# A change to a kernel

A Trainium2 kernel in raw Bass for eight cores. Each change is traced through the code before it is run; then its result is given, and at the end why.

## The inputs

From the reference program:

~~~python
D_MODEL = 2048
BATCH = 4
SEQ = 2048
DEPTH = 2
DEC_BATCH = 32
DEC_SEQ = 1
PAST_LEN = 16384
MIX_WIDTH = D_MODEL
ATTN_WIDTH = MIX_WIDTH // 2
GM_WIDTH = MIX_WIDTH - ATTN_WIDTH
HEAD_DIM = 64
N_HEADS = ATTN_WIDTH // HEAD_DIM
N_KV_HEADS = N_HEADS // 4
GQA_GROUP = N_HEADS // N_KV_HEADS
WINDOW = 128
ROPE_THETA = 10000.0
CHUNK = 128
GM_HEADS = 8
GM_HD = GM_WIDTH // GM_HEADS
D_FF = 11 * D_MODEL // 4
CONV_W = 3
KV_WIDTH = N_KV_HEADS * HEAD_DIM
IN_COLS = ATTN_WIDTH + 2 * KV_WIDTH + 2 * GM_WIDTH
EPS = 1e-6
NEG = -1e30
def setup_inputs(seed: int = 0) -> dict:
    key = jax.random.key(seed)
    ks = jax.random.split(key, 24)
    nrm = lambda k, shape, s: jax.random.normal(k, shape, dtype=jnp.float32) * s
    D = D_MODEL
    return {
        "x_prompt": nrm(ks[0], (BATCH, SEQ, D), 1.0),
        "x_sample": nrm(ks[1], (DEC_BATCH, DEC_SEQ, D), 1.0),
        "cache_k": nrm(ks[2], (DEPTH, DEC_BATCH, WINDOW, N_KV_HEADS, HEAD_DIM), 1.0),
        "cache_v": nrm(ks[3], (DEPTH, DEC_BATCH, WINDOW, N_KV_HEADS, HEAD_DIM), 1.0),
        "state_conv": nrm(ks[4], (DEPTH, DEC_BATCH, CONV_W - 1, D_FF), 1.0),
        "c_prompt": nrm(ks[5], (BATCH, D), 1.0),
        "c_sample": nrm(ks[6], (DEC_BATCH, D), 1.0),
        "w_ada": nrm(ks[7], (DEPTH, D, 6 * D), 0.3 * D ** -0.5),
        "b_ada": nrm(ks[8], (DEPTH, 6 * D), 0.02),
        "g_norm1": 1.0 + nrm(ks[9], (DEPTH, D), 0.02),
        "g_norm2": 1.0 + nrm(ks[10], (DEPTH, D), 0.02),
        "w_in": nrm(ks[11], (DEPTH, D, IN_COLS), D ** -0.5),
        "gm_gain": 1.0 + nrm(ks[12], (DEPTH, GM_WIDTH), 0.02),
        "gm_ws": nrm(ks[13], (DEPTH, GM_HEADS, CHUNK, CHUNK), CHUNK ** -0.5),
        "gm_bs": 1.0 + nrm(ks[14], (DEPTH, GM_HEADS, CHUNK), 0.02),
        "sinks": nrm(ks[15], (DEPTH, N_HEADS), 1.0),
        "w_out": nrm(ks[16], (DEPTH, MIX_WIDTH, D), MIX_WIDTH ** -0.5),
        "w_gate": nrm(ks[17], (DEPTH, D, D_FF), D ** -0.5),
        "w_up": nrm(ks[18], (DEPTH, D, D_FF), D ** -0.5),
        "conv_w": nrm(ks[19], (DEPTH, CONV_W, D_FF), CONV_W ** -0.5),
        "conv_b": nrm(ks[20], (DEPTH, D_FF), 0.02),
        "w_down": nrm(ks[21], (DEPTH, D_FF, D), D_FF ** -0.5),
        "g_final": 1.0 + nrm(ks[22], (D,), 0.02),
    }
~~~

## The kernel

This version passes the check below. Parts that the changes do not touch are left out, as marked.

~~~python
import contextlib
import numpy as np
import concourse.bass as bass
import concourse.mybir as mybir
from concourse.bass_utils import run_bass_kernel_spmd
F32 = mybir.dt.float32
BF16 = mybir.dt.bfloat16
AF = mybir.ActivationFunctionType
ALU = mybir.AluOpType
AX = mybir.AxisListType
D = 2048
NCH = 16
DFF = 5632
NFF = 44
SG = 4
# ... lines 16 to 19 left out
XW = PC - X0 + SG
PAST = 16384
EPS = 1e-6
NEG = -1e30
# ... lines 24 to 26 left out
AWAY = 3
# ... lines 28 to 80 left out
    def up(self, name, key=None, by=1):
        sem = self.sem(name)
        self.n[name] += by
        self.now[name, key] = self.n[name]
        return sem, by
    def at(self, name, key=None):
        sem = self.sem(name)
        return sem, (self.noted[name, key] if self.noted is not None else 1)
def slab_homes(noted):
    home, before = [], []
    inside = [None] * (NS + 2 * FAR)
    for s, key in enumerate(SLABS):
        l, homes = key[1], range(NS)
        if key in [("gu", 0, 0), ("gu", 1, 0)]:
            inside[NS:NS + FAR] = [s] * FAR
        elif key in [("kv", 0, 0), ("kv", 1, 0)]:
# ... lines 97 to 109 left out
def emit(nc, es, noted):
# ... lines 111 to 135 left out
    x_keep = nc.dram_tensor("x_keep", [128, NCH - AWAY, XW], F32, kind="Internal").ap()
    T = Counts(nc, es, noted)
    up, at = T.up, T.at
# ... lines 139 to 169 left out
    ident, ones, mean = tabb("ident"), tabb("ones"), tabb("mean")
    bank = [es.enter_context(nc.psum_tensor("P%d" % i, [128, 512], F32)) for i in range(8)]
    bankb = [b[:, :].bitcast(BF16) for b in bank]
    turn = [0]
    around = [8]
    busy = [("banks", None)] * 8
    at_bank = {}
    def nxt():
        b = turn[0]
        turn[0] = (b + 1) % around[0]
        return b
    home, before = slab_homes(noted)
# ... lines 182 to 199 left out
    def pe_ada(l, j):
# ... lines 201 to 204 left out
        pe.wait_ge(*at(*busy[b]))
# ... lines 206 to 212 left out
        busy[b] = ("ada_add", (l, j))
# ... lines 214 to 220 left out
    def dve_gain(l, pi):
# ... lines 222 to 224 left out
        dve.scalar_tensor_tensor(out=A5[:, 2 * l + pi, :, :], in0=modT[:, l, off:off + 16, :], scalar=1.0,
                                 in1=tab("g", (2 * pi + l) * 16, (2 * pi + l) * 16 + 16).unsqueeze(2).to_broadcast(
                                     [128, 16, 5]), op0=ALU.add, op1=ALU.mult).then_inc(*up("gain5", (l, pi)))
# ... lines 228 to 246 left out
    def norm_act_square(nm, n, c4, ready):
        a, b = TILES[nm][n]
        for name, key in ready:
            act.wait_ge(*at(name, key))
        old = prior(nm, n, 2 - c4)
        if old:
            act.wait_ge(*at("nrm_mm", old))
        act.activation(out=sq[c4 % 2][:, :, 0:b - a], in_=x_cols(nm, n, c4), func=AF.Square).then_inc(
            *up("nrm_sq", (nm, n, c4)))
    def norm_pe_mean(nm, n, c4):
        a, b = TILES[nm][n]
        if c4 == 0:
            at_bank["nrm", nm, n] = 7
            pe.wait_ge(*at(*busy[7]))
# ... lines 261 to 265 left out
        busy[7] = ("nrm_sqrt", (nm, n))
# ... lines 267 to 271 left out
    def norm_dve_root(nm, n):
        a, b = TILES[nm][n]
        dve.wait_ge(*at("nrm_sqrt", (nm, n)))
        dve.reciprocal(out=rs[n][:, 0:b - a], in_=rs[n][:, 0:b - a]).then_inc(*up("nrm_rs", (nm, n)))
    def norm_dve_step(nm, n, c4, h_free):
# ... lines 277 to 284 left out
        old = prior(nm, n, 2 - c4)
        if old:
            dve.wait_ge(*at("h_act", old))
            if TILES[old[0]][old[1]][1] == PC + SG:
                dve.wait_ge(*at("h_dve", old))
        t = tn[c4 % 2]
        dve.tensor_tensor(out=t[:, :, 0:w], in0=x_cols(nm, n, c4), in1=rs[n][:, 0:w].unsqueeze(1).to_broadcast([128, 4, w]),
                          op=ALU.mult).then_inc(*up("nrm_t", (nm, n, c4)))
        if last:
# ... lines 294 to 297 left out
            dve.tensor_tensor(out=t[:, :, p:w], in0=t[:, :, p:w], in1=A5[:, 2 * l + pi, 4 * c4:4 * c4 + 4, 1:5],
                              op=ALU.mult).then_inc(*up("nrm_ts", (nm, c4)))
# ... lines 300 to 303 left out
    def norm_dve_flag(nm):
        dve.wait_ge(*at("h_act", (nm, 0, 3)))
        dve.tensor_scalar(out=hT[:, :, hc(382):hc(384)], in0=hT[:, :, hc(382):hc(384)], scalar1=tab("flag"),
                          scalar2=None, op0=ALU.mult).then_inc(*up("h_flag", nm))
# ... lines 308 to 358 left out
    def prologue():
# ... lines 360 to 389 left out
        def dve_pair(k):
            ch, last = 2 * k, k == 7
            dve.wait_ge(*at("ada_add", (0, k)))
            dve.scalar_tensor_tensor(out=A5[:, 0, ch:ch + 2, :], in0=modT[:, 0, 16 + ch:18 + ch, :], scalar=1.0,
                                     in1=tab("g", ch, ch + 2).unsqueeze(2).to_broadcast([128, 2, 5]), op0=ALU.add,
                                     op1=ALU.mult).then_inc(*up("gain2", k))
            for n in range(nt):
# ... lines 397 to 404 left out
                src = x0[:, ch:ch + 2, :] if a < X0 else xT[:, ch:ch + 2, xc(a):xc(b)]
                if k == 0:
                    dve.wait_ge(*at("nrm_rs", (nm, n)))
                dve.tensor_tensor(out=t[:, 0:2, 0:w], in0=src, in1=rs[n][:, 0:w].unsqueeze(1).to_broadcast([128, 2, w]),
                                  op=ALU.mult).then_inc(*up("nrm_t", (nm, n, k)))
# ... lines 410 to 412 left out
                ins = dve.tensor_scalar(out=hT[:, ch + 1, hc(a):hc(a) + p], in0=t[:, 1, 0:p], scalar1=A5[:, 0, ch + 1, 0:1],
                                        scalar2=modT[:, 0, ch + 1, 0:1], op0=ALU.mult, op1=ALU.add)
                if end:
                    dve.tensor_tensor(out=t[:, 0:2, p:w], in0=t[:, 0:2, p:w], in1=A5[:, 0, ch:ch + 2, 1:5],
                                      op=ALU.mult).then_inc(*up("nrm_ts", (nm, k)))
# ... lines 418 to 455 left out
        def dve_side():
# ... lines 457 to 459 left out
            dve.tensor_scalar(out=nsk[:, :], in0=tab("sk"), scalar1=-1.0, scalar2=None, op0=ALU.mult).then_inc(*up("nsk", 0))
            dve.tensor_scalar(out=nskr[:, :], in0=tab("skr"), scalar1=-1.0, scalar2=None, op0=ALU.mult).then_inc(
# ... lines 462 to 476 left out
    def mixing_memory(l):
        groups = list(range(LAYER[l]["kb"], 11)) + ["s"]
        NG = len(groups)
        off = [8192 * FAR]
        def mem(name, shape, dt=F32):
            size = int(np.prod(shape[1:])) * (4 if dt == F32 else 2)
            t = place_away("%s_%d" % (name, l), off[0], shape, dt)
            off[0] += -(-size // 32) * 32
            return t
        M = dict(groups=groups, NG=NG, ggf=mem("ggf", [128, 1024]), ggs=mem("ggs", [SG, 1024]), gain=mem("gain_t", [128, 1024]),
                 wraw=mem("wraw", [128, 8, 128]))
        M["rows"] = off[0] // (4 * XW)
        M.update(wm=mem("wm", [128, 8, 128], BF16), junk=mem("junk", [128, 512], BF16), ssq=mem("ssq", [128, NG, 2]),
                 rstd=mem("rstd", [128, NG, 2]), wsd=mem("wsd", [SG, 8, SG], BF16),
                 Gall=mem("Gall", [128, 8, NG, 128], BF16))
        def gelu(ps, n):
            b = groups[n]
            if b == "s":
                return M["ggs"][0:SG, ps * 512:ps * 512 + 512]
            if b == 10:
                return M["ggf"][:, ps * 512:ps * 512 + 512]
            return M["Gall"][:, 4 * ps:4 * ps + 4, n, :]
        M["gelu"] = gelu
        return M
    def attention(l):
        nm = (l, 0)
        L = LAYER[l]
        kb0, qb0, o0 = L["kb"], L["qb"], L["o0"]
        qh = 128 * qb0 - 4
        NK = 11 - kb0
        kvs = list(range(kb0, 11)) + ["small"]
        qs = list(range(qb0, 11)) + ["small"]
        nq = len(qs)
        WX = PC + SG - o0
        offs = [0]
        def mem(name, shape, dt=F32):
            size = int(np.prod(shape[1:])) * (4 if dt == F32 else 2)
            t = place("%s_%d" % (name, l), offs[0], shape, dt)
            offs[0] += -(-size // 32) * 32
            return t
        KT = mem("KT", [128, 2, NK * 128], BF16)
        ksm = mem("ksm", [128, 2, 8], BF16)
        V = mem("V", [128, NK, 128], BF16)
        Vsm = mem("Vsm", [128, 128], BF16)
        kb = [mem("kb%d" % i, [128, 128], BF16) for i in range(2)]
        ta = mem("ta", [128, 512])
        tb = mem("tb", [128, 512])
        cK = mem("cK", [64, 8, 128], BF16)
        cV = mem("cV", [128, 8, 64], BF16)
        hsk = mem("hsk", [128, NCH, 8], BF16)
        hsq = mem("hsq", [128, NCH, 8], BF16)
        Qz = mem("Qz", [64, 2, 160], BF16)
        Qe = mem("Qe", [64, 2, 32], BF16)
        Ps = mem("Ps", [64, 136], BF16)
        PTs = mem("PTs", [128, 64], BF16)
        PTx = mem("PTx", [8, 64], BF16)
# ... lines 533 to 538 stand in the diff
        offs[0], o_end = o_out, offs[0]
        kf, ks_, vf, vs_ = [mem("st_" + c, [128, 128]) for c in ("kf", "ks", "vf", "vs")]
        offs[0] = o_end
        assert offs[0] <= ACTA, offs[0]
        actA = place("actA_%d" % l, ACTA, [128, 8, WX], BF16)
# ... lines 544 to 549 stand in the diff
                return b - 1
            return 10 + l + (1 if kind == "q" else 0)
        def rows(b):
            return 8 if b == "small" else 128
        def pe_kv(p, n):
            s = SLAB["kv", l, p]
            b = kvs[n]
            R = rows(b)
            q = nxt()
            at_bank["kv", p, n] = q
            if p == 0 and b != "small":
                pe_h(nm, tile_of(nm, 128 * b + 128))
            pe.wait_ge(*at(*busy[q]))
            v = slab(s, 16)
            if p == 0 and b == "small":
                pe.wait_ge(*at("h_small", l))
            cols = (lambda c: hsk[:, c, :]) if b == "small" else (lambda c: hT[:, c, hc(128 * b):hc(128 * b + 128)])
# ... lines 567 to 570 left out
            busy[q] = ("v_copy", (l, p, n))
        def pe_ktr(p, n):
            b = kvs[n]
            R = rows(b)
            q = nxt()
            at_bank["ktr", p, n] = q
            pe.wait_ge(*at("k_rope", (l, p, n)))
            pe.wait_ge(*at(*busy[q]))
            for i in range(2):
                for par in range(2):
                    ins = pe.transpose(out=bankb[q][64 * par:64 * par + 64, i * 128:i * 128 + R],
                                       in_=kb[n % 2][0:R, i * 64:(i + 1) * 64], identity=ident[0:R, 0:R])
            ins.then_inc(*up("k_tr", (l, p, n)))
            busy[q] = ("k_T", (l, p, n))
        def pe_q(p, n):
            b = qs[n]
            R = rows(b)
            q = 6 + n % 2
            at_bank["q", p, n] = q
            pe.wait_ge(*at(*busy[q]))
            cols = (lambda c: hsq[:, c, :]) if b == "small" else (lambda c: hT[:, c, hc(128 * b):hc(128 * b + 128)])
            for half in range(2):
# ... lines 593 to 599 left out
                if n == nq - 1:
                    done(s, "q_mm", (l, p, n))
            ins.then_inc(*up("q_mm", (l, p, n)))
            busy[q] = ("q_rope", (l, p, n))
        def pe_qtr(p, n):
            q = nxt()
            at_bank["qtr", p, n] = q
            pe.wait_ge(*at("q_rope", (l, p, n)))
            pe.wait_ge(*at(*busy[q]))
            src = qb[n % 2]
            if qs[n] == "small":
                for i in range(2):
                    for par in range(2):
                        for jj in range(2):
                            h = 4 * i + 2 * jj + par
                            r = i * 32 + par * 16 + jj * 8
                            ins = pe.transpose(out=bankb[q][0:64, r:r + 8], in_=src[0:8, h * 64:(h + 1) * 64],
                                               identity=ident[0:8, 0:8])
            else:
                for c in range(4):
                    ins = pe.transpose(out=bankb[q][:, c * 128:(c + 1) * 128], in_=src[:, c * 128:(c + 1) * 128],
                                       identity=ident)
            ins.then_inc(*up("q_tr", (l, p, n)))
            busy[q] = ("q_Ts" if qs[n] == "small" else "q_T", (l, p, n))
        def pe_scores(p, n):
            pe.wait_ge(*at("q_Ts" if qs[n] == "small" else "q_T", (l, p, n)))
            if qs[n] == "small":
                q = nxt()
                at_bank["s", p, n, 0] = q
                pe.wait_ge(*at("cache_in", (l, p)))
                pe.wait_ge(*at(*busy[q]))
# ... lines 631 to 636 left out
                ins = pe.matmul(bank[q][0:64, 0:136], ident[0:64, 0:64], tabb("smask")[0:64, :], start=False, stop=True)
                ins.then_inc(*up("s_mm", (l, p, n, 1)))
                busy[q] = ("exp", (l, p, n, 1))
                return
            k0 = (qs[n] - 1 - kb0) * 128
            v = 1 if qs[n] == 3 else 0
            for i in range(2):
                two = (nxt(), nxt())
                for par, q in enumerate(two):
                    at_bank["s", p, n, 2 * i + par] = q
                    pe.wait_ge(*at(*busy[q]))
                for jj in range(2):
                    for par, q in enumerate(two):
                        pe.matmul(bank[q][:, jj * 256:jj * 256 + 256], qT[64 * par:64 * par + 64, 2 * i + jj, :],
                                  KT[64 * par:64 * par + 64, i, k0:k0 + 256], start=(jj == 0), stop=False)
                for q in two:
                    ins = pe.matmul(bank[q][:, :].rearrange("p (j n) -> p j n", j=2), ident,
                                    tabb("mask", v * 256, v * 256 + 256).unsqueeze(1).to_broadcast([128, 2, 256]),
                                    start=False, stop=True)
                    busy[q] = ("exp", (l, p, n, i))
                ins.then_inc(*up("s_mm", (l, p, n, i)))
        def pe_ptr(p, n):
            if qs[n] == "small":
                q = nxt()
                at_bank["pt", p, n, 0] = q
                pe.wait_ge(*at("p_norm", (l, p, n, 1)))
                pe.wait_ge(*at(*busy[q]))
                pe.transpose(out=bankb[q][:, 0:64], in_=Ps[:, 0:128], identity=ident[0:64, 0:64])
                pe.transpose(out=bankb[q][0:8, 64:128], in_=Ps[:, 128:136], identity=ident[0:64, 0:64]).then_inc(
                    *up("p_tr", (l, p, n, 1)))
                busy[q] = ("p_T", (l, p, n, 1))
                return
# ... lines 669 to 675 stand in the diff
                        for jj in range(2):
                            k = par * 4 + kc * 2 + jj
                            ins = pe.transpose(out=bankb[q][:, k * 128:(k + 1) * 128],
                                               in_=P[i][:, par * 2 + jj, kc * 128:(kc + 1) * 128], identity=ident)
                ins.then_inc(*up("p_tr", (l, p, n, i)))
                busy[q] = ("p_Td" if i else "p_T", (l, p, n, i))
        def pe_values(p, n):
            q = nxt()
            at_bank["o", p, n] = q
            pe.wait_ge(*at(*busy[q]))
            if qs[n] == "small":
                pe.wait_ge(*at("p_T", (l, p, n, 1)))
                for i in range(2):
                    for par in range(2):
                        o = bank[q][64 * par:64 * par + 64, i * 16:i * 16 + 16].rearrange("p (j t) -> p j t", j=2)
                        r = i * 32 + par * 16
                        a = PTs[:, r:r + 16].rearrange("p (j t) -> p j t", j=2)
                        x = PTx[:, r:r + 16].rearrange("p (j t) -> p j t", j=2)
                        for k in range(4):
                            pe.matmul(o[:, :, 4 + k:5 + k], cV[:, i * 4 + k, :], a[:, :, 4 + k:5 + k], start=True, stop=False)
                            pe.matmul(o[:, :, 4 + k:5 + k], Vsm[0:8, i * 64:(i + 1) * 64], x[:, :, 4 + k:5 + k],
                                      start=False, stop=True)
                        pe.matmul(o[:, :, 0:4], V[:, 0, i * 64:(i + 1) * 64], a[:, :, 0:4], start=True, stop=False)
                        ins = pe.matmul(o[:, :, 0:4], Vsm[0:8, i * 64:(i + 1) * 64], x[:, :, 0:4], start=False, stop=True)
            else:
# ... lines 701 to 713 stand in the diff
            R = SG if b == "s" else 128
            q = nxt()
            at_bank["gv", ps, n] = q
            pe.wait_ge(*at(*busy[q]))
            g0 = hc(PC) if b == "s" else hc(128 * b)
            for half in range(2):
                s = SLAB["gv", l, ps, half]
# ... lines 721 to 726 left out
                if n == NG - 1:
                    done(s, "gv_mm", (l, ps, n))
            ins.then_inc(*up("gv_mm", (l, ps, n)))
            busy[q] = ("gv_gelu", (l, ps, n))
        def pe_side():
            around[0], turn[0] = 6, 0
            for p in range(2):
                pe_slab(SLAB["kv", l, p])
                early = 2 if l and p == 0 else 0
                for t in range(len(kvs) + 1):
                    if early and t == 6:
                        pe_q(p, 0)
                        pe_q(p, 1)
                    if t < len(kvs):
                        pe_kv(p, t)
                    if t >= 1:
# ... lines 743 to 753 stand in the diff
                        pe_gv(p, t - 3)
                    if 0 <= t - 3 < nq:
                        pe_ptr(p, t - 3)
                    if ada and 1 <= t <= 8:
                        pe_ada(0, ada[8 * p + t - 1][2])
                    if 0 <= t - 2 < nq:
                        pe_scores(p, t - 2)
            around[0] = 8
        def act_exp(p, n):
            if qs[n] == "small":
# ... lines 764 to 766 left out
                act.activation(out=Ps[:, :], in_=bank[q][0:64, 0:136], func=AF.Exp, bias=s[0:64, 1, 0:1], scale=0.125,
                               accum_out=s[0:64, 3, 0:1]).then_inc(*up("exp", (l, p, n, 1)))
# ... lines 769 to 771 left out
            for i in range(2):
# ... lines 773 to 776 left out
                elif p:
                    act.wait_ge(*at("p_tr", (l, p - 1, nq - 2, i)))
                for hh in range(4):
                    q = at_bank["s", p, n, 2 * i + hh // 2]
                    ins = act.activation(out=P[i][:, hh, :], in_=bank[q][:, (hh % 2) * 256:(hh % 2) * 256 + 256],
                                         func=AF.Exp, bias=s[:, 1, hh:hh + 1], scale=0.125, accum_out=s[:, 3, hh:hh + 1])
                ins.then_inc(*up("exp", (l, p, n, i)))
                act.wait_ge(*at("sink", (l, p, n, i)))
                act.activation(out=s[:, 4, :], in_=s[:, 2, :], func=AF.Exp).then_inc(*up("e_sink", (l, p, n, i)))
        def act_qT(p, n):
            q = at_bank["qtr", p, n]
            act.wait_ge(*at("q_tr", (l, p, n)))
            if qs[n] == "small":
# ... lines 790 to 792 left out
            act.activation(out=qT[:, :, :].rearrange("p c n -> p (c n)"), in_=bankb[q][:, 0:512], func=AF.Copy).then_inc(
                *up("q_T", (l, p, n)))
        def act_pT(p, n):
            if qs[n] == "small":
                q = at_bank["pt", p, n, 0]
                act.wait_ge(*at("p_tr", (l, p, n, 1)))
                act.activation(out=PTs[:, :], in_=bankb[q][:, 0:64], func=AF.Copy)
                act.activation(out=PTx[:, :], in_=bankb[q][0:8, 64:128], func=AF.Copy).then_inc(*up("p_T", (l, p, n, 1)))
                return
            q = at_bank["pt", p, n, 0]
            act.wait_ge(*at("p_tr", (l, p, n, 0)))
            if n:
                act.wait_ge(*at("pv_mm", (l, p, n - 1)))
            else:
                act.wait_ge(*at("kv_out", (l, p)))
# ... lines 808 to 824 stand in the diff
            b = kvs[n]
            R = rows(b)
            q = at_bank["kv", p, n]
            act.wait_ge(*at("k_rope", (l, p, n)))
            dst = Vsm[0:8, :] if b == "small" else V[:, b - kb0, :]
            if b in (10, "small"):
                f = vf if b == 10 else vs_
                act.activation(out=f[0:R, :], in_=bank[q][0:R, 128:256], func=AF.Copy).then_inc(*up("v_f32", (l, p, n)))
            act.activation(out=dst, in_=bank[q][0:R, 128:256], func=AF.Copy).then_inc(*up("v_copy", (l, p, n)))
        def act_kT(p, n):
            b = kvs[n]
            R = rows(b)
            q = at_bank["ktr", p, n]
            act.wait_ge(*at("k_tr", (l, p, n)))
            dst = ksm[:, :, :] if b == "small" else KT[:, :, (b - kb0) * 128:(b - kb0 + 1) * 128]
            act.activation(out=dst, in_=bankb[q][:, 0:256].rearrange("p (i n) -> p i n", i=2)[:, :, 0:R],
                           func=AF.Copy).then_inc(*up("k_T", (l, p, n)))
        def act_gelu(ps, n):
            R = SG if M["groups"][n] == "s" else 128
            act.wait_ge(*at("gv_mm", (l, ps, n)))
            if l and n == ps == 0:
                act.wait_ge(*at("x_kept", 2))
            src = bank[at_bank["gv", ps, n]][0:R, :]
            if M["groups"][n] not in (10, "s"):
                src = src.rearrange("p (h c) -> p h c", h=4)
            act.activation(out=M["gelu"](ps, n), in_=src, func=AF.Gelu_apprx_tanh).then_inc(*up("gv_gelu", (l, ps, n)))
        def act_side():
            if l:
                act.wait_ge(*at("keep_out", 0))
            for p in range(2):
                if p:
                    act.wait_ge(*at("pv_mm", (l, p - 1, nq - 1)))
                    act.wait_ge(*at("kv_out", (l, p - 1)))
                for t in range(len(kvs) + 1):
                    if t < len(kvs):
# ... lines 860 to 877 stand in the diff
            ns = tab("nsin", ri * 32, ri * 32 + 32)[0:R, :].unsqueeze(1).to_broadcast([R, nh, 32])
            a = ta[0:R, 0:64 * nh]
            b = tb[0:R, 0:64 * nh].rearrange("p (h a f) -> p h a f", h=nh, a=2)
            dve.tensor_tensor(out=a.rearrange("p (g f) -> p g f", f=32), in0=src.rearrange("p (g f) -> p g f", f=32),
                              in1=cb, op=ALU.mult)
            dve.tensor_tensor(out=b[:, :, 0, :], in0=x[:, :, 1, :], in1=ns, op=ALU.mult)
            dve.tensor_tensor(out=b[:, :, 1, :], in0=x[:, :, 0, :], in1=sn, op=ALU.mult).then_inc(*up("rope_t", key))
            dve.wait_ge(*at("rope_t", key))
            return dve.tensor_tensor(out=dst, in0=a, in1=tb[0:R, 0:64 * nh], op=ALU.add)
        def dve_small_h():
            dve.wait_ge(*at("h_act", (nm, len(TILES[nm]) - 1, 3)))
            dve.wait_ge(*at("h_dve", (nm, len(TILES[nm]) - 1, 3)))
            for dst, g in ((hsk, 128 * kb0 - 4), (hsq, qh)):
# ... lines 891 to 893 left out
        def dve_k(p, n):
            b = kvs[n]
            R = rows(b)
# ... lines 897 to 904 left out
            elif p:
                dve.wait_ge(*at("q_rope", (l, p - 1, nq - 1)))
            dst = kb[n % 2][0:R, :]
            if b in (10, "small"):
                f = kf if b == 10 else ks_
                if p:
                    dve.wait_ge(*at("pv_mm", (l, p - 1, nq - 1)))
# ... lines 912 to 919 left out
        def dve_q(p, n):
            b = qs[n]
            R = rows(b)
            q = at_bank["q", p, n]
            dve.wait_ge(*at("q_mm", (l, p, n)))
            if n >= 2:
                dve.wait_ge(*at("q_tr", (l, p, n - 2)))
            elif p:
                dve.wait_ge(*at("q_tr", (l, p - 1, nq - 2 + n)))
            if n:
                dve.wait_ge(*at("q_rope", (l, p, n - 1)))
            else:
# ... lines 932 to 937 stand in the diff
            src = bankb[q][0:64, 0:64].rearrange("p (i r) -> p i r", i=2)
            dve.wait_ge(*at("q_tr", (l, p, n)))
            dve.wait_ge(*at("Qz_zero", l))
            if p:
                dve.wait_ge(*at("s_mm", (l, p - 1, n, 1)))
            dve.tensor_copy(out=Qe[:, :, :], in_=src)
            s4 = bankb[q][0:64, 0:64].rearrange("p (i h t) -> p i h t", i=2, h=4)
# ... lines 945 to 949 left out
        def dve_max(p, n):
            if qs[n] == "small":
# ... lines 952 to 955 left out
                if p:
                    dve.wait_ge(*at("p_norm", (l, p - 1, n, 1)))
# ... lines 958 to 960 left out
                dve.scalar_tensor_tensor(out=s[0:64, 1, 0:1], in0=s[0:64, 0, 0:1], scalar=-0.125,
                                         in1=nskr[0:64, 2 * l + p:2 * l + p + 1], op0=ALU.mult, op1=ALU.min).then_inc(
# ... lines 963 to 967 left out
            for i in range(2):
# ... lines 969 to 972 left out
                if n or p:
                    dve.wait_ge(*at("p_norm", (l, p, n - 1, i) if n else (l, p - 1, nq - 2, i)))
                for par in range(2):
                    q = at_bank["s", p, n, 2 * i + par]
                    ins = dve.tensor_reduce(out=s[:, 0, 2 * par:2 * par + 2],
# ... lines 978 to 980 left out
                dve.scalar_tensor_tensor(out=s[:, 1, :], in0=s[:, 0, :], scalar=-0.125, in1=nsk[:, o:o + 4], op0=ALU.mult,
# ... lines 982 to 985 left out
        def dve_pnorm(p, n):
            for i in (1,) if qs[n] == "small" else range(2):
                small = qs[n] == "small"
                s = st[2] if small else st[i]
                key = (l, p, n, i)
                R, w = (64, 1) if small else (128, 4)
                dve.wait_ge(*at("exp", key))
                dve.wait_ge(*at("e_sink", key))
# ... lines 994 to 1005 stand in the diff
            q = at_bank["pt", p, n, 1]
            dve.wait_ge(*at("p_tr", (l, p, n, 1)))
            if n:
                dve.wait_ge(*at("pv_mm", (l, p, n - 1)))
            else:
                dve.wait_ge(*at("kv_out", (l, p)))
            dve.tensor_copy(out=PT[1][:, :, :].rearrange("p c n -> p (c n)"), in_=bankb[q][:, :]).then_inc(
                *up("p_Td", (l, p, n, 1)))
        def dve_gv(ps, n):
            b = M["groups"][n]
            R = SG if b == "s" else 128
            g = M["gelu"](ps, n)
            flat = b in (10, "s")
            dve.wait_ge(*at("gv_gelu", (l, ps, n)))
            if n == ps == 0:
                dve.memset(M["ssq"][:, :, :], 0.0).then_inc(*up("gv_zero", l))
# ... lines 1022 to 1030 stand in the diff
            dve.memset(Qz[:, :, :], 0.0).then_inc(*up("Qz_zero", l))
            for p in range(2):
                for t in range(len(kvs)):
                    if p == 0 and kvs[t] == "small":
# ... lines 1035 to 1040 stand in the diff
                        dve_q(p, t - 1)
                    if 0 <= t - 3 < nq:
                        dve_pnorm(p, t - 3)
                    if t - 2 == nq - 1:
                        dve_small_q(p)
                    if 0 <= t - 3 < nq:
                        dve_pT(p, t - 3)
                    if ada and 1 <= t <= 8:
                        dve_ada(0, ada[8 * p + t - 1][2])
                    if 0 <= t - 3 < NG:
                        dve_gv(p, t - 3)
        def pool_side():
            for p in range(2):
                for key in [("kv", l, p), ("q", l, p, 0), ("q", l, p, 1), ("gv", l, p, 0), ("gv", l, p, 1)]:
                    pool_slab(SLAB[key])
                if p:
                    pool.wait_ge(*at("pv_mm", (l, p - 1, nq - 1)))
# ... lines 1058 to 1066 left out
        def sp_side():
# ... lines 1068 to 1070 left out
            sp.dma_start(out=M["wraw"][:, :, :].rearrange("p h n -> p (h n)"), in_=wsT_d[l]).then_inc(*up("gm_in", (l, 0), 16))
            sp.dma_start(out=M["gain"][:, :], in_=gain_d[l:l + 1, :].to_broadcast([128, 1024])).then_inc(*up("gm_in", l, 16))
# ... lines 1073 to 1084 left out
        return actA, qs, M
    def dve_into_x(l, gate, m, b, a, z, wait, mark):
# ... lines 1087 to 1089 left out
        ins = dve.scalar_tensor_tensor(out=xT[:, m, xc(a):xc(a) + p], in0=bank[b][:, 0:p],
                                       scalar=modT[:, l, gate + m, 0:1], in1=xT[:, m, xc(a):xc(a) + p], op0=ALU.mult,
# ... lines 1092 to 1095 left out
    def dve_samples(l, gate, wait, key, m0=0, m1=NCH):
        dve.wait_ge(*at(*wait))
        dve.tensor_tensor(out=sacc[:, m0:m1, :], in0=sacc[:, m0:m1, :], in1=modT[:, l, gate + m0:gate + m1, 1:5],
                          op=ALU.mult).then_inc(*up("x_s1", key))
# ... lines 1100 to 1102 left out
    def pe_out(l, kind, act_of, order, tiles, extra):
        seen = []
        o0 = LAYER[l]["o0"]
        for n, (j, ti) in enumerate(order):
            s = SLAB[kind, l, j]
            a, z = tiles[ti]
            if j not in seen:
                pe_slab(s)
                seen.append(j)
            v = slab(s, 8)
            for mi in range(4):
                b = nxt()
                m = 4 * j + mi
                at_bank[kind, m, ti] = b
                pe.wait_ge(*at(*busy[b]))
# ... lines 1118 to 1121 left out
                busy[b] = ("out_add", (l, kind, m, ti))
            done(s, "out_mm", (l, kind, m, ti))
            extra(n)
    def gated_mlp(l, nm2, actA, nq, M):
        L = LAYER[l]
        gb0, qb0, o0 = L["kb"], L["qb"], L["o0"]
        nh = 128 * qb0 - o0
        groups, NG = M["groups"], M["NG"]
# ... lines 1130 to 1134 left out
        wm, gain, ggf, ggs, wraw, ssq, rstd, wsd, Gall = (M[k] for k in ("wm", "gain", "ggf", "ggs", "wraw", "ssq", "rstd",
                                                                       "wsd", "Gall"))
        AHEAD = 3
        rows = AWAY + M["rows"]
# ... lines 1139 to 1143 left out
        def pe_u(h):
# ... lines 1145 to 1148 left out
            for ti, (a, z) in enumerate(tiles):
                q = nxt()
                at_bank["u", h, ti] = q
                pe.wait_ge(*at(*busy[q]))
# ... lines 1153 to 1156 left out
                busy[q] = ("u_gelu", (l, h, ti))
# ... lines 1158 to 1160 left out
        def pe_spatial(h):
            for x, blocks in enumerate(banks_s):
                q = nxt()
                at_bank["sg", h, x] = q
                pe.wait_ge(*at(*busy[q]))
# ... lines 1166 to 1179 left out
        def pe_side():
# ... lines 1181 to 1194 left out
            for p in range(2):
                pe.wait_ge(*at("o_T", (l, p, nq - 1)))
# ... lines 1197 to 1204 left out
        def act_side():
# ... lines 1206 to 1208 left out
            for h in range(8):
                if h == 1:
                    for n in (NG - 1, NG - 2):
                        R = grows(groups[n])
# ... lines 1213 to 1216 left out
                for ti, (a, z) in enumerate(tiles):
                    act.wait_ge(*at("u_mm", (l, h, ti)))
                    if h == ti == 0:
                        act.wait_ge(*at("pv_mm", (l, 1, nq - 1)))
# ... lines 1221 to 1238 left out
        def dve_side():
            dve.wait_ge(*at("gv_ssq", (l, 1, NG - 1)))
            dve.tensor_tensor(out=rstd[:, :, 0], in0=ssq[:, :, 0], in1=ssq[:, :, 1], op=ALU.add).then_inc(*up("gv_sum", l))
            dve.wait_ge(*at("gm_in", l))
            dve.tensor_tensor(out=wm[:, :, :], in0=wraw[:, :, :], in1=tabb("tri").unsqueeze(1).to_broadcast([128, 8, 128]),
                              op=ALU.mult).then_inc(*up("wm", l))
# ... lines 1245 to 1249 left out
            dve.reciprocal(out=rstd[:, :, 1], in_=rstd[:, :, 1]).then_inc(*up("gv_rstd", l))
            dve.wait_ge(*at("gv_rstd", l))
            for n in [NG - 1, NG - 2] + list(range(NG - 2)):
                b = groups[n]
                R = grows(b)
# ... lines 1255 to 1297 left out
        def sp_side():
# ... lines 1299 to 1305 left out
            for m, end, done_by in ((AWAY, rows, None), (rows, NCH, ("sg_mm", (l, 7, 2)))):
                if done_by:
                    sp.wait_ge(*at(*done_by))
                src = x_keep[:, m - AWAY:end - AWAY, xc(o0):XW] if l else x_d[:, m:end, :]
                sp.dma_start(out=xT[:, m:end, xc(o0):XW] if l else xT[:, m:end, :], in_=src).then_inc(
                    *up("x_back%d" % (m > AWAY), l, 16))
        pe_side(), act_side(), dve_side(), pool_side(), sp_side()
    def channel_mlp(l, nm2, nm_next):
        L = LAYER[l]
# ... lines 1315 to 1338 left out
        def pe_down(g, m, ti):
# ... lines 1340 to 1345 left out
            pe.wait_ge(*at(*busy[b]))
# ... lines 1347 to 1354 left out
        def pe_last(m, ti):
# ... lines 1356 to 1358 left out
            pe.wait_ge(*at(*busy[b]))
# ... lines 1360 to 1373 left out
        def pe_gate(fc, ti):
# ... lines 1375 to 1380 left out
            pe.wait_ge(*at(*busy[b]))
# ... lines 1382 to 1386 left out
        def pe_up(fc, ti):
# ... lines 1388 to 1391 left out
            pe.wait_ge(*at(*busy[b]))
# ... lines 1393 to 1424 left out
        def act_tap0(fc, ti):
# ... lines 1426 to 1431 left out
            old = c_before(fc, ti)
            if old:
                act.wait_ge(*at("glu", old))
# ... lines 1435 to 1471 left out
        def dve_glu(fc, ti):
# ... lines 1473 to 1477 left out
            dve.tensor_tensor(out=gT[(fc // 4) % 2][:, fc % 4, fw(a):fw(z)], in0=ring_c(fc, ti)[:, 0:z - a],
                              in1=bank[at_bank["up", fc, ti]][:, 0:z - a], op=ALU.mult).then_inc(*up("glu", (l, fc, ti)))
        def dve_side():
            cw = lambda t: tab("cw", l * 132 + t * 44, l * 132 + t * 44 + 44).unsqueeze(2).to_broadcast([128, NFF, SG])
            dve.wait_ge(*at("state_in", l))
            dve.tensor_tensor(out=pre[:, :, :], in0=st[:, 0, :, :], in1=cw(0), op=ALU.mult).then_inc(*up("pre", (l, 0)))
            dve.tensor_tensor(out=ptmp[:, :, :], in0=st[:, 1, :, :], in1=cw(1), op=ALU.mult).then_inc(*up("pre", (l, 1)))
# ... lines 1485 to 1521 left out
        def final_dve(n, c4):
# ... lines 1523 to 1526 left out
            dve.tensor_tensor(out=v, in0=v, in1=rs[n][:, 0:z - a].unsqueeze(1).to_broadcast([128, 4, z - a]),
                              op=ALU.mult).then_inc(*up("fin_t", (n, c4)))
# ... lines 1529 to 1569 left out
    for l in range(2):
        actA, qs, M = attention(l)
# ... lines 1572 to 1613 left out
def kernel(**inputs):
# ... lines 1615 to 1623 left out
    for s, key in enumerate(SLABS):
# ... lines 1625 to 1648 left out
    jj = np.arange(128)[:, None]; ii = np.arange(128)[None, :]
# ... lines 1650 to 1652 left out
    small = np.full((64, 136), NEG, np.float32)
# ... lines 1654 to 1665 left out
    for ci in range(8):
# ... lines 1667 to 1682 left out
        tb = table.copy()
# ... lines 1684 to 1708 left out
    R = res.results
# ... lines 1710 to 1736 left out
~~~

## The check

Each version is built for the chip and then run in the instruction-level simulator with its race detector on. The run must end, and the outputs must be finite and agree with the reference within bounds. A version can fail by a data race, a semaphore race, a deadlock, NaN or inf, wrong values, a read of memory that it has not written, or a refusal by the build. The simulator fills memory that was never written with NaN and refuses most reads of bytes that still belong to an earlier tile.

## Change 1, to the kernel above

~~~diff
--- before.py
+++ after.py
@@ -533,6 +533,7 @@
         st = [mem("st%d" % i, [128, 7, 4]) for i in range(3)]
         qb = [mem("qb%d" % i, [128, 512], BF16) for i in range(2)]
         qT = mem("qT", [128, 4, 128], BF16)
+        rden = mem("rden", [128, 2, 2, 2])
         P = [mem("Pr%d" % i, [128, 4, 256], BF16) for i in range(2)]
         o_out = offs[0]
         PT = [mem("PT%d" % i, [128, 8, 128], BF16) for i in range(2)]
@@ -544,6 +545,7 @@
         M = mixing_memory(l)
         NG = M["NG"]
         ac = lambda g: g - o0
+        O = M["junk"][:, :].rearrange("p (c r d) -> p c r d", c=4, r=2)
         ada = [("ada", 0, j) for j in range(16, 32)] if l == 0 else []
         def rope_index(kind, b):
             if b != "small":
@@ -669,7 +671,7 @@
             for i in range(2):
                 q = nxt()
                 at_bank["pt", p, n, i] = q
-                pe.wait_ge(*at("p_norm", (l, p, n, i)))
+                pe.wait_ge(*at("exp", (l, p, n, i)))
                 pe.wait_ge(*at(*busy[q]))
                 for par in range(2):
                     for kc in range(2):
@@ -701,13 +703,26 @@
                 pe.wait_ge(*at("p_T", (l, p, n, 0)))
                 pe.wait_ge(*at("p_Td", (l, p, n, 1)))
                 for i in range(2):
-                    for par in range(2):
-                        for kc in range(2):
-                            ins = pe.matmul(bank[q][64 * par:64 * par + 64, i * 256:(i + 1) * 256],
-                                            V[:, qs[n] - 1 - kb0 + kc, i * 64:(i + 1) * 64],
-                                            PT[i][:, par * 4 + kc * 2:par * 4 + kc * 2 + 2, :], start=(kc == 0),
-                                            stop=(kc == 1))
+                    for jj in range(2):
+                        for par in range(2):
+                            o = (2 * i + jj) * 128 + par * 64
+                            for kc in range(2):
+                                ins = pe.matmul(bank[q][:, o:o + 64], PT[i][:, par * 4 + kc * 2 + jj, :],
+                                                V[:, qs[n] - 1 - kb0 + kc, i * 64:(i + 1) * 64], start=(kc == 0),
+                                                stop=(kc == 1))
             ins.then_inc(*up("pv_mm", (l, p, n)))
+            busy[q] = ("o_T" if qs[n] == "small" else "o_norm", (l, p, n))
+        def pe_otr(p, n):
+            if qs[n] == "small":
+                return
+            q = nxt()
+            at_bank["ot", p, n] = q
+            pe.wait_ge(*at("o_norm", (l, p, n)))
+            pe.wait_ge(*at(*busy[q]))
+            for c in range(4):
+                ins = pe.transpose(out=bankb[q][:, c * 128:(c + 1) * 128],
+                                   in_=O[:, c, :, :].rearrange("p r d -> p (r d)"), identity=ident)
+            ins.then_inc(*up("o_tr", (l, p, n)))
             busy[q] = ("o_T", (l, p, n))
         def pe_gv(ps, n):
             b = M["groups"][n]
@@ -743,11 +758,13 @@
                         pe_ktr(p, t - 1)
                 pe.wait_ge(*at("k_T", (l, p, len(kvs) - 1)))
                 pe.wait_ge(*at("v_copy", (l, p, len(kvs) - 1)))
-                for t in range(nq + 4):
+                for t in range(nq + 5):
                     if early <= t < nq:
                         pe_q(p, t)
                     if 0 <= t - 2 < nq:
                         pe_qtr(p, t - 2)
+                    if 0 <= t - 5 < nq:
+                        pe_otr(p, t - 5)
                     if 0 <= t - 4 < nq:
                         pe_values(p, t - 4)
                     if 0 <= t - 3 < NG:
@@ -808,17 +825,18 @@
             act.activation(out=PT[0][:, :, :].rearrange("p c n -> p (c n)"), in_=bankb[q][:, :], func=AF.Copy).then_inc(
                 *up("p_T", (l, p, n, 0)))
         def act_o(p, n):
-            q = at_bank["o", p, n]
             b = qs[n]
-            act.wait_ge(*at("pv_mm", (l, p, n)))
-            src = bank[q][:, 0:512].rearrange("p (c n) -> p c n", c=4)
             if b == "small":
+                q = at_bank["o", p, n]
+                act.wait_ge(*at("pv_mm", (l, p, n)))
                 src = bank[q][:, 0:32].rearrange("p (c n) -> p c n", c=4)
                 h = 128 * qb0 - o0
                 act.activation(out=actA[:, 4 * p:4 * p + 4, 0:h], in_=src[:, :, 4 - h:4], func=AF.Copy)
                 act.activation(out=actA[:, 4 * p:4 * p + 4, ac(PC):ac(PC) + SG], in_=src[:, :, 4:8],
                                func=AF.Copy).then_inc(*up("o_T", (l, p, n)))
             else:
+                act.wait_ge(*at("o_tr", (l, p, n)))
+                src = bankb[at_bank["ot", p, n]][:, 0:512].rearrange("p (c n) -> p c n", c=4)
                 act.activation(out=actA[:, 4 * p:4 * p + 4, ac(128 * b):ac(128 * b) + 128], in_=src,
                                func=AF.Copy).then_inc(*up("o_T", (l, p, n)))
         def act_kv(p, n):
@@ -860,18 +878,23 @@
                         act_kv(p, t)
                     if t >= 1:
                         act_kT(p, t - 1)
-                for t in range(nq + 4):
+                for t in range(nq + 5):
                     if 0 <= t - 3 < nq:
                         act_exp(p, t - 3)
                     if 0 <= t - 2 < nq:
                         act_qT(p, t - 2)
-                    if 0 <= t - 4 < nq:
+                    if 0 <= t - 5 < nq and qs[t - 5] != "small":
+                        act_o(p, t - 5)
+                    if t - 4 == nq - 1:
                         act_o(p, t - 4)
                     if 0 <= t - 3 < NG:
                         act_gelu(p, t - 3)
                     if 0 <= t - 3 < nq:
                         act_pT(p, t - 3)
+        roped, summed = [], []
         def dve_rope(key, src, dst, nh, R, ri):
+            if summed:
+                dve.wait_ge(*at(*summed[-1]))
             x = src.rearrange("p (h a f) -> p h a f", h=nh, a=2)
             cb = tab("cos", ri * 32, ri * 32 + 32)[0:R, :].unsqueeze(1).to_broadcast([R, 2 * nh, 32])
             sn = tab("sin", ri * 32, ri * 32 + 32)[0:R, :].unsqueeze(1).to_broadcast([R, nh, 32])
@@ -932,6 +955,7 @@
                 dve.wait_ge(*at("k_rope", (l, p, len(kvs) - 1)))
             dve_rope((l, "q", p, n), bank[q][0:R, :], qb[n % 2][0:R, :], 8, R, rope_index("q", b)).then_inc(
                 *up("q_rope", (l, p, n)))
+            roped.append(("q_rope", (l, p, n)))
         def dve_small_q(p):
             n = nq - 1
             q = at_bank["qtr", p, n]
@@ -994,12 +1018,28 @@
                 dve.tensor_tensor(out=s[0:R, 5, 0:w], in0=s[0:R, 3, 0:w], in1=s[0:R, 4, 0:w], op=ALU.add).then_inc(
                     *up("den", key))
                 dve.wait_ge(*at("den", key))
-                dve.reciprocal(out=s[0:R, 6, 0:w], in_=s[0:R, 5, 0:w]).then_inc(*up("rden", key))
-                dve.wait_ge(*at("rden", key))
-                for hh in range(w):
-                    part = Ps[:, :] if small else P[i][:, hh, :]
-                    ins = dve.tensor_scalar(out=part, in0=part, scalar1=s[0:R, 6, hh:hh + 1], scalar2=None, op0=ALU.mult)
-                ins.then_inc(*up("p_norm", key))
+                if small:
+                    dve.reciprocal(out=s[0:R, 6, 0:w], in_=s[0:R, 5, 0:w]).then_inc(*up("rden", key))
+                    dve.wait_ge(*at("rden", key))
+                    dve.tensor_scalar(out=Ps[:, :], in0=Ps[:, :], scalar1=s[0:R, 6, 0:1], scalar2=None,
+                                      op0=ALU.mult).then_inc(*up("p_norm", key))
+                else:
+                    dve.reciprocal(out=rden[:, i, :, :].rearrange("p j r -> p r j"),
+                                   in_=s[:, 5, :].rearrange("p (r j) -> p r j", r=2)).then_inc(*up("p_norm", key))
+        def dve_o(p, n):
+            if qs[n] == "small":
+                return
+            q = at_bank["o", p, n]
+            dve.wait_ge(*at("pv_mm", (l, p, n)))
+            dve.wait_ge(*at("p_norm", (l, p, n, 1)))
+            old = o_before(p, n)
+            if old:
+                dve.wait_ge(*at("o_tr", (l, *old)))
+            dve.tensor_tensor(out=O[:, :, :, :], in0=bank[q][:, 0:512].rearrange("p (c r d) -> p c r d", c=4, r=2),
+                              in1=rden[:, :, :, :].rearrange("p i j r -> p (i j) r").unsqueeze(3).to_broadcast(
+                                  [128, 4, 2, 64]), op=ALU.mult).then_inc(*up("o_norm", (l, p, n)))
+        def o_before(p, n):
+            return (p, n - 1) if n else (p - 1, nq - 2) if p else None
         def dve_pT(p, n):
             if qs[n] == "small":
                 return
@@ -1022,9 +1062,11 @@
                 dve.wait_ge(*at("gv_zero", l))
             else:
                 dve.wait_ge(*at("gv_ssq", (l, ps, n - 1) if n else (l, ps - 1, NG - 1)))
-            o = M["junk"][0:R, :] if flat else M["junk"][0:R, :].rearrange("p (h c) -> p h c", h=4)
+            dve.wait_ge(*at(*roped[-1]))
+            o = tb[0:R, :] if flat else tb[0:R, :].rearrange("p (h c) -> p h c", h=4)
             dve.scalar_tensor_tensor(out=o, in0=g, scalar=1.0, in1=g, op0=ALU.mult, op1=ALU.mult,
                                      accum_out=M["ssq"][0:R, n, ps:ps + 1]).then_inc(*up("gv_ssq", (l, ps, n)))
+            summed.append(("gv_ssq", (l, ps, n)))
         def dve_side():
             if l:
                 dve.wait_ge(*at("keep_out", 0))
@@ -1035,6 +1077,8 @@
                         dve_small_h()
                     dve_k(p, t)
                 for t in range(nq + 4):
+                    if 0 <= t - 4 < nq:
+                        dve_o(p, t - 4)
                     if 0 <= t - 3 < nq:
                         dve_max(p, t - 3)
                     if 0 <= t - 1 < nq:
~~~

### Trace

1. The hunks in order.
   - `rden` `[128,2,2,2]` F32 is added to the attention memory (32 bytes).
   - `O` becomes a `[128,4,2,64]` view of the bf16 `junk`.
   - `pe_ptr` waits on `exp` instead of `p_norm`.
   - `pe_values` swaps operands: the output is 128 queries by 64 columns, and the bank is released by `o_norm` (small: `o_T`). New `pe_otr` takes a bank under `"ot"`, signals `o_tr` and is released by `o_T`.
   - The PE loop runs to `nq + 5`, with `pe_otr(t-5)` before `pe_values(t-4)`.
   - `act_o` reads the transposed bank. The ACT loop runs to `nq + 5`.
   - `roped` and `summed` order users of `tb`. `dve_pnorm` writes `rden`. `dve_o` is new. `dve_gv` dumps its product into `tb`.
   - The DVE loop puts `dve_o(t-4)` in front of `dve_max(t-3)`.

2. Layout. `act_exp` puts head `hh` in `bank[q]` with `hh // 2` = par and `hh % 2` = jj, so `s[:, 5, :]` viewed as `"p (r j)"` has r = par. `rden[:, i]` is written through `"p j r -> p r j"` and read as `"p (i j) r"`, so c = 2i + jj and r = par. The matmul writes at `(2 * i + jj) * 128 + par * 64`, offsets 0 to 448, 64 wide, which fills all 512 columns. Transposing chunk c gives partition 64·par + d, which is the old layout. The values agree.

3. PSUM accumulation in `pe_values`. Each 64-column group has `start=(kc == 0)` and finishes with kc = 1 before the next group starts. The Trainium skill says that the first matmul of a group clears the written bits of the whole bank, not the data, so finished groups keep their sums. Closed.

4. Operand legality. `dve_o` reads one PSUM tensor and one SBUF tensor and writes bf16 to SBUF. The transposes write a bf16 view from bf16 `O`. Both fit the engines' access rules.

5. `rden` has one copy: can `dve_pnorm(p, n+1)` overwrite it before `dve_o(p, n)` has read it? DVE issues `dve_o(n)` at t = n+4, and `dve_pnorm(n+1)` comes later in that iteration. Between them stands `dve.wait_ge(*at("den", key))`, on a DVE instruction issued after `dve_o(n)`. ScalarE and VectorE queues are strict FIFO, so this closes it.

6. `tb` sharing. `dve_gv` waits on `roped[-1]`. Its first call is at t = 3, when `dve_q` 0 to 2 have been appended. `dve_rope` waits on `summed[-1]`, which covers the K ropes of p = 1 too. Later users of that arena in `gated_mlp` are placed in lines left out, so this is not decided here.

7. `junk` as `O`. The first `dve_o` is at t = 4, after `dve_gv(0, 0)` at t = 3. That call waited on `gv_gelu`, itself behind `x_kept` in layer 1. `o_before` makes `dve_o(n)` wait for `o_tr` of n-1, which PE issues at t = n+4, ahead of `pe_values(n)`. Closed.

8. Loop ends. `pe_otr` of the last full block, n = nq-2, is at t = nq+3, and ACT's matching `act_o` is at the same t. The longer range adds no gv call beyond `NG`.

9. Bank rotation. `pe_side` sets `around[0], turn[0] = 6, 0`, and `pe_q` uses banks 6 and 7 outside the rotation. So a bank taken by `nxt()` is the one taken six calls earlier. The tail of a PE iteration is `pe_scores(p, t - 2)`, with four calls: i = 0 takes s0 and s1, i = 1 takes s2 and s3. The next iteration begins with `pe_qtr` (one call), then `pe_otr` (one call, from t = 5 on), then `pe_values`.

10. First trips, p = 0.
   - PE t = 4 ends with `pe_scores(0, 2)`: call its banks k, k+1, k+2, k+3. `busy` of k and k+1 is `("exp", (l, 0, 2, 0))`; of k+2 and k+3 it is the i = 1 key.
   - PE t = 5: `pe_q` takes no rotation bank, `pe_qtr(0, 3)` takes k+4, and `pe_otr(0, 0)` takes k+5.
   - `pe_values(0, 1)` then takes k+6, which is bank k modulo 6.
   - No ada or gv call falls between, so layer 0's `pe_ada` calls do not shift this distance.

11. So `pe_values(0, 1)` meets `pe.wait_ge(*at(*busy[q]))` with `busy[q]` = `exp` of block 2, i = 0. Who provides that? `act_exp(0, 2)` uses `bias=s[:, 1, hh:hh + 1]`, and `s[:, 1, :]` is written by `dve_max(0, 2)`. ACT's exact wait line is left out, but this data dependence must be ordered in the passing code, so the `exp` increment follows `dve_max(0, 2)`.

12. Where is `dve_max(0, 2)` on DVE? In iteration t = 5, after the new `dve_o(0, 1)` of the same iteration. `dve_o(0, 1)` begins with `dve.wait_ge(*at("pv_mm", (l, p, n)))`, key (l, 0, 1). That increment is attached to the last matmul of `pe_values(0, 1)`, which is the instruction group waiting in step 11.

13. The loop is complete: PE `pe_values(0, 1)` waits on `exp(0,2,0)`; ACT's exp waits on DVE `dve_max(0, 2)`; that stands behind `dve_o(0, 1)` in DVE's in-order queue; `dve_o(0, 1)` waits on `pv_mm(0,1)` from PE. Could a smaller shape avoid it? Only if nq left block 2 without four score banks or left out `pe_qtr(0, 3)`. The `LAYER` table is not printed, but eight `ada` steps per pass over t = 1 to 8 within `range(nq + 5)`, and within DVE's `range(nq + 4)`, need nq of at least 5 in layer 0.

14. Comparison with the old order. There `pe_values` stood five calls after s0, one short of the bank, so it took the bank of the allocation before s0. `pe_gv` was the call that met s0, and DVE's `dve_max(t-3)` was first in its iteration, with no wait on `pv_mm(t-4)` before it. The added `ot` allocation moves `pe_values` onto s0's bank, and `dve_o` in front of `dve_max` closes the circle. At t = 4 the circle is absent, because `pe_otr` is not yet running and `dve_o(0, 0)` needs only `pe_values(0, 0)`, whose bank is an older one.

15. Weighing. The layout, `rden`, `O` and the printed `tb` ordering hold. The cycle is fixed by queue order and bank count, so it is met on every schedule in layer 0, first pass, t = 5, before any output. The forecast is that PE, ACT and DVE wait on each other for ever.

Verdict before the run: it deadlocks (chance of passing: 3 in 100).

### Result

The version deadlocked.

~~~text
DeadlockException: Deadlock detected!
simulate(): machine quiescent with 5 timeline(s) still parked — deadlock:
  Core 0: DVE waits for PE, PE waits for ACT, ACT waits for DVE.
  Core 0: DVE is stuck at I-5089 (EventSemaphore, just before kernel.py:1038): pv_mm (Sem145) is 1 and must be >= 2. PE I-1842 (Matmult, kernel.py:710) would add 1, but comes 18 instructions after I-1824, where PE is stuck; 36 more instructions would add to it.
  Core 0: PE is stuck at I-1824 (EventSemaphore, just before kernel.py:710): exp (Sem140) is 4 and must be >= 5. ACT I-4397 (Activation, kernel.py:798) would add 1, but comes 5 instructions after I-4392, where ACT is stuck; 67 more instructions would add to it.
  Core 0: ACT is stuck at I-4392 (EventSemaphore, just before kernel.py:798): nm (Sem153) is 4 and must be >= 5. DVE I-5098 (TensorScalarPtr, kernel.py:1005) would add 1, but comes 9 instructions after I-5089, where DVE is stuck; 67 more instructions would add to it.
  Core 0: SP is stuck at I-6088 (EventSemaphore, just before kernel.py:1121): k_f32 (Sem159) is 2 and must be >= 3. DVE I-5534 (TensorTensor, kernel.py:909) would add 1, but comes 445 instructions after I-5089, where DVE is stuck; 5 more instructions would add to it.
  Core 0: PL is stuck at I-6044 (EventSemaphore, just before kernel.py:193): ada_mm (Sem110) is 20 and must be >= 21. PE I-1913 (Matmult, kernel.py:209) would add 1, but comes 89 instructions after I-1824, where PE is stuck; 75 more instructions would add to it.
~~~

## Trying a fix

Steps 10 to 13 found it. `pv_mm` 1 of 2 is `dve_o(0, 1)`, `exp` 4 of 5 is `pe_values(0, 1)`, and `nm` 4 of 5 is the maximum for block 2, behind `dve_o`. SP and PL only follow. A repair must issue `dve_max` first.

~~~diff
--- before.py
+++ after.py
@@ -1078,8 +1078,8 @@
                     dve_k(p, t)
                 for t in range(nq + 4):
+                    if 0 <= t - 3 < nq:
+                        dve_max(p, t - 3)
                     if 0 <= t - 4 < nq:
                         dve_o(p, t - 4)
-                    if 0 <= t - 3 < nq:
-                        dve_max(p, t - 3)
                     if 0 <= t - 1 < nq:
                         dve_q(p, t - 1)
~~~

`dve_max(t - 3)` needs only scores of the previous PE iteration, so `exp` can free the bank for `pe_values`. With ten or eleven allocations per iteration, every bank wait then points backwards. `dve_o` still precedes `dve_pnorm`, which overwrites `rden`. The main risk is a race this hang hid: `dve_gv` now writes `tb` until the last group, and `gated_mlp` reuses that arena at places not printed. Its likely early wait on the sums makes that risk modest. Chance of passing: 77 in 100.

The patched version passed the check.

The run confirms the reordered loop in the simulator; it was not run on a chip. The patch cures the fault and keeps the whole change, giving up `dve_o` ahead of `dve_max`. Two words go too far. `dve_max` needs not "only scores" but also `p_norm` of the block before. "A repair must issue" it first overlooks other repairs. Moving `pe_otr(p, t - 5)` behind `pe_values(p, t - 4)` keeps `pe_values` off the first score bank but is not enough alone: `pe_otr(0, 0)` would then meet that bank, and `dve_o(0, 1)`, still ahead of `dve_max(0, 2)`, also waits for its `o_tr`. A second copy of `O`, with `dve_o` waiting for `o_tr` of two blocks before, would open that circle too; this was not tested. The wait on the sums is printed at the head of DVE's side of `gated_mlp`; that the later users of the arena stand behind it rests on left-out lines.

## Why change 1 failed

The rule comes from the code: banks 0 to 5 rotate (`around[0], turn[0] = 6, 0`), and each call waits for the last user of its bank. In the starting kernel `pe_gv` met the first score bank, and `dve_max(p, t - 3)` headed DVE's iteration, with no wait on `pv_mm` of the block before in front of it. The change's call in `pe_otr` moved `pe_values` onto that bank, whose release by `exp` needs `dve_max`, and the change put `dve_o`, which waits for the `pv_mm` of that same `pe_values`, ahead of `dve_max`.

On a chip the same unsatisfiable waits would hang it: the Trainium skill calls the VectorE and ScalarE queues strict FIFO and lists unsatisfiable waits as a cause of hangs (not run).

The trace in hindsight. The forecast was right, and steps 9 to 13 decided it. The words "before any output" in step 15 are not borne out: `pe_values(0, 0)` had run, and `act_pT(0, 0)` before it had passed its wait on `kv_out` of the first pass.

Step 11 rested on ACT's left-out wait line, inferred from the data dependence; the message names it as `nm`. Step 13 inferred `nq` of at least 5 without the `LAYER` table, and the stall bears out that block 2 is reached. Step 6 left later users of the `tb` arena open; the patched version keeps that sharing and passed.

To carry over. When a change adds an allocation to a rotating set of PSUM banks, recount which earlier user each later allocation waits for, then check that no engine puts a wait on that later work ahead of the instruction that frees the bank.
